# A change to a kernel

A Trainium2 kernel in raw Bass. Each change is traced through the code before it is run; then its result is given, and at the end why.

## The inputs

From the reference program:

~~~python
D_MODEL = 1024
BATCH = 1
SEQ = 1024
DEPTH = 2
CTX_LEN = 256
GRID_W = 64
F32 = jnp.float32
GLA_HEADS = 4
GLA_DK = 64
GLA_DV = 64
GLA_GATE_RANK = 16
GLA_GATE_NORM = 16.0
GLA_CHUNK = 64
DIFF_HEADS = 4
DIFF_DH = 32
DIFF_DV = 2 * DIFF_DH
SWA_HEADS = 8
SWA_KV_HEADS = 2
SWA_Q_PER_KV = SWA_HEADS // SWA_KV_HEADS
SWA_DH = 64
WINDOW = 128
BLOCK = 128
ROPE_BASE = 10000.0
GLA_QK_W = GLA_HEADS * GLA_DK
GLA_V_W = GLA_HEADS * GLA_DV
DIFF_QK_W = DIFF_HEADS * 2 * DIFF_DH
DIFF_V_W = DIFF_HEADS * DIFF_DV
SWA_Q_W = SWA_HEADS * SWA_DH
SWA_KV_W = SWA_KV_HEADS * SWA_DH
IN_SPLITS = (GLA_QK_W, GLA_QK_W, GLA_V_W, GLA_V_W, GLA_GATE_RANK, GLA_GATE_RANK,
             DIFF_QK_W, DIFF_QK_W, DIFF_V_W, SWA_Q_W, SWA_KV_W, SWA_KV_W)
IN_WIDTH = 2 * GLA_QK_W + 2 * GLA_V_W + 2 * GLA_GATE_RANK + 2 * DIFF_QK_W + DIFF_V_W + SWA_Q_W + 2 * SWA_KV_W
MIX_WIDTH = GLA_V_W + DIFF_V_W + SWA_Q_W
FFN_HIDDEN = ((8 * D_MODEL // 3 + 255) // 256) * 256
def setup_inputs(seed: int = 0) -> dict:
    key = jax.random.key(seed)
    ks = jax.random.split(key, 20)
    D = D_MODEL
    def nrm(k, shape, s):
        return jax.random.normal(k, shape, F32) * s
    return {
        'x': nrm(ks[0], (BATCH, SEQ, D), 1.0),
        'c': nrm(ks[1], (BATCH, D), 1.0),
        'ctx': nrm(ks[2], (BATCH, CTX_LEN, D), 1.0),
        'c_ctx': nrm(ks[3], (D,), 1.0),
        'w_ada': nrm(ks[4], (DEPTH, D, 6 * D), 0.5 * D ** -0.5),
        'b_ada': nrm(ks[5], (DEPTH, 6 * D), 0.02),
        'w_in': nrm(ks[6], (DEPTH, D, IN_WIDTH), D ** -0.5),
        'w_gla_gate': nrm(ks[7], (DEPTH, 2, GLA_GATE_RANK, GLA_QK_W), GLA_GATE_RANK ** -0.5),
        'b_gla_gate': nrm(ks[8], (DEPTH, 2, GLA_QK_W), 0.1),
        'gla_norm_g': 1.0 + nrm(ks[9], (DEPTH, GLA_DV), 0.02),
        'diff_lambda': nrm(ks[10], (DEPTH, 4, DIFF_DH), 0.1),
        'diff_norm_g': 1.0 + nrm(ks[11], (DEPTH, DIFF_DV), 0.02),
        'swa_sink': nrm(ks[12], (DEPTH, SWA_HEADS), 0.5),
        'w_out': nrm(ks[13], (DEPTH, MIX_WIDTH, D), MIX_WIDTH ** -0.5 * DN_BETA),
        'ln_g': 1.0 + nrm(ks[14], (DEPTH, 2, D), 0.02),
        'ln_b': nrm(ks[15], (DEPTH, 2, D), 0.02),
        'w_ffn_gate': nrm(ks[16], (DEPTH, D, FFN_HIDDEN), D ** -0.5),
        'w_ffn_up': nrm(ks[17], (DEPTH, D, FFN_HIDDEN), D ** -0.5),
        'w_ffn_down': nrm(ks[18], (DEPTH, FFN_HIDDEN, D), FFN_HIDDEN ** -0.5 * DN_BETA),
    }
def setup_inputs(seed=0):
    import zlib
    import numpy as np
    out = dict(_drawn_inputs(seed))
    spreads = {}
    factors = {'ctx': 5.035,
     'b_ada': 4.993,
     'w_gla_gate': 7.588,
     'b_gla_gate': 8.0,
     'gla_norm_g': 51.24,
     'diff_lambda': 8.0,
     'diff_norm_g': 44.266,
     'swa_sink': 200.0}
    for name, (base, spread) in spreads.items():
        noise = np.random.default_rng([zlib.crc32(name.encode()), seed]).standard_normal(out[name].shape)
        drawn = base * np.exp(spread * noise) if base else spread * noise
        out[name] = __import__('jax').numpy.asarray(drawn.astype(out[name].dtype))
    for name, factor in factors.items():
        out[name] = (out[name] * factor).astype(out[name].dtype)
    return out
~~~

## The kernel

This version passes the check below. Parts that the changes do not touch are left out, as marked.

~~~python
import math
from contextlib import ExitStack
import concourse.bass as bass
import concourse.mybir as mybir
F32 = mybir.dt.float32
F32R = mybir.dt.float32r
I32 = mybir.dt.int32
ALU = mybir.AluOpType
ACT = mybir.ActivationFunctionType
AX = mybir.AxisListType
P = 128
LAYERS = 2
D = 1024
KT = D // P
N_CTX, N_LAT = 256, 1024
T = N_CTX + N_LAT
CTX_TILES, LAT_TILES = N_CTX // P, N_LAT // P
TILES = CTX_TILES + LAT_TILES
BANK = 512
# ... lines 20 to 36 left out
NCH = T // CH
LEVELS = [64, 32, 16, 8, 4, 2, 1]
DIFF_HEADS, DIFF_DH = 4, 32
SWA_HEADS, SWA_Q_PER_KV, SWA_DH = 8, 4, 64
SWA_KEYS = N_CTX + 3 * P
# ... lines 42 to 56 left out
        self.r, self.units, self.before = r, units, before
# ... lines 58 to 76 left out
    def sem(name):
        return nc.alloc_semaphore(phase + name)
# ... lines 79 to 85 left out
        sb, ps, sem = allocators(nc, ctx, "ada_")
# ... lines 87 to 134 left out
def norm_tiles(nc, t, res, kind, layer, tiles, last):
    with nc.cleanup_on_exit(), ExitStack() as ctx:
        sb, ps, sem = allocators(nc, ctx, f"norm_{kind}{layer}_")
# ... lines 138 to 153 left out
        gate = sb(nm + "gate", [P, 2, D]) if post else None
# ... lines 155 to 157 left out
        scale = sb(nm + "scale", [P, 2, KT])
# ... lines 159 to 229 left out
        def _(sp):
# ... lines 231 to 235 left out
            def step(i, r, live):
# ... lines 237 to 242 left out
                if has_chunk(i, r - MUL, live, MUL):
                    u = r - MUL
                    l, cols = chunk(i, u)
                    bias = t["b_ada"][l:l + 1, cols].to_broadcast([2, BANK])
                    if not isinstance(i, int) or chunk_count(i, u) > 2:
                        wait_apart(sp, row_done, chunk_count(i, u) - 2, sp_passed)
                    sp.dma_start(aB[:, u % 2, :], bias).then_inc(bias_in[u % 2], 16)
# ... lines 250 to 307 left out
        def _(dve):
            if attn:
                for k in range(KT):
                    dve.wait_ge(wo_hi, k + 1)
                    dve.tensor_tensor(wolo[:, k, :], staging[k % NS], wohi[:, k, :].bitcast(F32), ALU.subtract).then_inc(wo_lo, 1)
            dve.wait_ge(const_in, const_loads)
            if modulated:
                dve.tensor_scalar(scale[:, streams[0]:2, :], scale[:, streams[0]:2, :], 1.0, None, ALU.add).then_inc(one_plus, 1)
# ... lines 316 to 327 left out
            def step(i, r, live):
                if post and live(SUM):
# ... lines 330 to 338 left out
                    dve.tensor_tensor(h[:, s, :], y, gate[:, stream(i, u), :], ALU.mult).then_inc(gated, 1)
# ... lines 340 to 372 left out
        def _(act):
# ... lines 374 to 381 left out
            def normalize(i, u, j, dst):
                s = u % 2
                act.wait_ge(mv_done[j], count(i, u))
                act.activation(sd[:, s, j:j + 1], mv[:, s, j, 1:2], ACT.Sqrt, bias=eps[:, 0:1]).then_inc(sd_done[j], 1)
# ... lines 386 to 388 left out
                act.activation(dst[:, s, :], h[:, s, :], ACT.Identity, scale=rstd[:, s, j:j + 1], bias=nmu[:, s, j:j + 1]).then_inc(normed[j], 1)
            def step(i, r, live):
# ... lines 391 to 395 left out
                if modulated and live(SPLIT):
                    u, s = r - SPLIT, (r - SPLIT) % 2
                    act.wait_ge(turned, count(i, u))
                    for k in range(KT):
                        m = act.activation(x[:, s, k * P:(k + 1) * P], TR[:, s, k, :], ACT.Identity,
                                           scale=scale[:, stream(i, u), k:k + 1], bias=shift[:, stream(i, u), k:k + 1])
# ... lines 402 to 408 left out
        def _(pool):
            pool.memset(eps[:, :], EPS).then_inc(eps_set, 1)
            for st in streams:
                if modulated:
                    for dst, at in ((shift, next_mod[1]), (scale, next_mod[2])):
                        pool.dma_start(dst[:, st, :], t["mod"][next_mod[0], 1 - st, at * D:(at + 1) * D].rearrange("(k p) -> p k", p=P)).then_inc(const_in, 16)
                if post:
                    pool.dma_start(gate[:, st, :], t["mod"][layer, 1 - st:2 - st, gate_at * D:(gate_at + 1) * D].to_broadcast([P, D])).then_inc(const_in, 16)
# ... lines 417 to 420 left out
            def step(i, r, live):
                if attn and live(0):
                    s = r % 2
                    pool.wait_ge(mix_hi, count(i, r))
                    pool.tensor_tensor(mlo[:, s, :, :], mix[:, 0, :, :], mhi[:, s, :, :].bitcast(F32), ALU.subtract).then_inc(mix_lo, 1)
# ... lines 426 to 429 left out
                if modulated and live(SPLIT):
# ... lines 431 to 433 left out
                    pool.tensor_tensor(ulo[:, :, at], x[:, s, :].rearrange("p (k n) -> p k n", k=KT), uhi[:, :, at].bitcast(F32), ALU.subtract).then_inc(u_lo, 1)
            stagger(pool, step)
def input_projection(nc, t, res, layer):
    with nc.cleanup_on_exit(), ExitStack() as ctx:
        sb, ps, sem = allocators(nc, ctx, f"in{layer}_")
# ... lines 439 to 484 left out
        def _(pool):
# ... lines 486 to 491 left out
            def split(n, i, s, first):
                pool.wait_ge(w_hi, n + 1)
                pool.tensor_tensor(wlo[:, s, :, :], raw[:, s, :].rearrange("p (k n) -> p k n", k=KT),
                                   whi[:, s, :, :].bitcast(F32), ALU.subtract).then_inc(w_ready, 1)
# ... lines 496 to 552 left out
        def _(dve):
            dve.wait_ge(rope_in, 32)
            def rope(n, i, s, table, first=False):
                m = n - PLAIN_TILES + 1
                x = stage[:, s, N_CTX:T]
                wait_apart(dve, evacuated, (n + 1) * NCHK, passed)
                dve.stream_shuffle(swap[:, s, :], x, MASK).then_inc(swapped, 1)
                dve.wait_ge(swapped, m)
                dve.tensor_tensor(x, x, cos[:, table, :], ALU.mult).then_inc(cos_done, 1)
                dve.tensor_tensor(swap[:, s, :], swap[:, s, :], sin[:, table, :], ALU.mult).then_inc(sin_done, 1)
                dve.wait_ge(cos_done, m)
                dve.wait_ge(sin_done, m)
                dve.tensor_tensor(x, x, swap[:, s, :], ALU.add).then_inc(roped, 1)
                dve.wait_ge(roped, m)
                if not first:
                    dve.wait_ge(stored_hl[s], (i - PLAIN_TILES // 2) * 32)
                dve.tensor_copy(shi[:, s, :], stage[:, s, :]).then_inc(out_hi, 1)
                dve.wait_ge(out_hi, m)
                dve.tensor_tensor(slo[:, s, :], stage[:, s, :], shi[:, s, :].bitcast(F32), ALU.subtract).then_inc(out_lo, 1)
            for s in range(2):
                rope(PLAIN_TILES + s, PLAIN_TILES // 2, s, 0, True)
            for lo, hi, table in ((T_DQ // 2 + 1, T_SQ // 2, 0), (T_SQ // 2, pairs, 1)):
                with dve.Fori(lo, hi) as i:
                    for s in range(2):
                        rope(i * 2 + s, i, s, table)
            rope(IN_TILES - 1, pairs, 0, 1)
def gated_linear_attention(nc, t, res, layer):
    with nc.cleanup_on_exit(), ExitStack() as ctx:
        sb, ps, sem = allocators(nc, ctx, f"gla{layer}_")
        nm = f"gla{layer}_"
        ident = res["ident"]
        H, STEPS, RING = 4, 5, 3
        NS = H * STEPS
        HALF = P // 2
        PAIRS = NCH // 2
        BACK = [1, 0] + list(range(NCH - 1, 1, -1))
        zs = sb(nm + "z", [P, T])
        wg = sb(nm + "wg", [P, 4, 2, HALF])
        lv = sb(nm + "levels", [P, 2 + len(LEVELS), P], F32R)
        ghi = sb(nm + "ghi", [P, NCH, 4 * P], F32R)
        glo = sb(nm + "glo", [P, NCH, 4 * P], F32R)
        kq = sb(nm + "kq", [P, 2, 2, T])
        E = sb(nm + "E", [P, 2, 2, T])
        X = sb(nm + "X", [P, RING, T])
        XAB = sb(nm + "XAB", [P, 2, 2, T])
        A = sb(nm + "A", [P, 2, NCH, P])
        V = sb(nm + "V", [P, NCH, 2 * P])
        KT_ = sb(nm + "KeT", [P, NCH, P])
        S = sb(nm + "S", [P, 2, NCH, HALF])
        dec = sb(nm + "dec", [P, 2, NCH])
        masks = sb(nm + "masks", [P, 10, HALF], I32)
        out = sb(nm + "out", [P, 2, T])
        go = sb(nm + "go", [P, 2, T])
        zero = sb(nm + "zero", [P, BANK], F32R)
        normg = sb(nm + "normg", [P, 1])
        block_mean = sb(nm + "block_mean", [P, P])
        eps = sb(nm + "eps", [P, 1])
        sd = sb(nm + "sd", [P, 2, 2 * NCH])
        rs = sb(nm + "rs", [P, 2, 2 * NCH])
        U = ps(nm + "unit", [P, 2, 3 * BANK])
        DP = ps(nm + "dist", [P, 2, BANK])
        load = {n: sem(f"gla_{n}_in") for n in ("z", "w", "lv", "v", "mask", "go", "g", "bm")}
        kq_in = [sem(f"kq_in{s}") for s in range(2)]
        tables, tables_set = 2 + len(LEVELS), sem("tables_set")
# ... lines 617 to 622 stand in the diff
        silu_done, gate_ready, squared, rs_done, og_done, stored = (
# ... lines 624 to 631 stand in the diff
            order.append(name)
            taker.append((engine, takes))
        for g in range(NS):
            h, p = divmod(g, STEPS)
            if p == 0:
                if h:
                    plan(("output", h - 1), "act", 1)
                plan(("keys", h), "act", 2)
                plan(("diagonal", h), "dve", 1)
            elif p == 1:
                plan(("level", h, 0), "act", 2)
                plan(("states", h), "dve", NCH - 1)
                plan(("level", h, 1), "act", 4)
            else:
                for l in range(2 * p - 2, min(2 * p, len(LEVELS))):
                    plan(("level", h, l), "dve", 2)
                if h == 2 and p == 3:
                    plan(("mean", 0), "act", 1)
                if h == 2 and p == 4:
                    plan(("root", 0), "dve", 1)
        for name, engine in ((("output", H - 1), "act"), (("mean", 1), "act"), (("root", 1), "dve")):
            plan(name, engine, 1)
        at = {name: n for n, name in enumerate(order)}
        def taken(name):
            engine = taker[at[name]][0]
            return sum(k for e, k in taker[:at[name] + 1] if e == engine)
        def left(name):
            return sum({"keys": 1, "level": 1, "diagonal": 1, "output": 4}.get(x[0], 0) for x in order[:at[name]])
        def made(name):
            return at[name] + 1
        pieces = [[range(4 * k, min(4 * k + 4, NCH)) for k in range(3)] if g % STEPS == 4 else [range(2 * k, 2 * k + 2) for k in range(PAIRS)]
                  for g in range(NS)]
        first_piece = [sum(len(x) for x in pieces[:g]) for g in range(NS + 1)]
        def levels_of(g):
            h, p = divmod(g, STEPS)
            return [] if p == 0 else list(range(2 * p - 2, min(2 * p, len(LEVELS))))
        def x_before(g):
            return sum(len(levels_of(j)) or 1 for j in range(g))
        def x_count(h, l):
            return x_before(h * STEPS + 1 + l // 2) + l % 2 + 1
        def ab_count(h):
            return x_before(h * STEPS) + 1
        def level_number(h, l):
            return h * len(LEVELS) + l
        def fslot(s, c):
            return U[:, s, c * HALF:(c + 1) * HALF]
        def bslot(s, c):
            return U[:, s, 3 * BANK - T // 2 + c * HALF:3 * BANK - T // 2 + (c + 1) * HALF]
        def chunk(c):
            return slice(c * P, (c + 1) * P)
        def halves(ap, m):
            return ap.rearrange("p (n h m) -> p n h m", h=2, m=m)
        UP, DOWN = slice(0, HALF), slice(HALF, P)
        @block.sync
        def _(sp):
            for base in (0, 64):
                sp.dma_start(zs[base:base + GATE_RANK, :], proj[T_Z * P:T_Z * P + GATE_RANK, 0:T]).then_inc(load["z"], 16)
                rows = slice(T_Z * P + GATE_RANK, T_Z * P + 2 * GATE_RANK)
                sp.dma_start(zs[base + GATE_RANK:base + 2 * GATE_RANK, 1:T], proj[rows, 0:T - 1]).then_inc(load["z"], 16)
                sp.dma_start(zs[base + GATE_RANK:base + 2 * GATE_RANK, 0:1], proj[rows, T - 1:T]).then_inc(load["z"], 16)
            sp.wait_ge(wg_zero, 1)
            for base in (0, 64):
                for d in range(2):
                    sp.dma_start(wg[base + d * GATE_RANK:base + (d + 1) * GATE_RANK, :, d, :],
                                 t["w_gate"][layer, d].rearrange("r (h k) -> r h k", h=H)).then_inc(load["w"], 16)
                    sp.dma_start(wg[base + 32:base + 33, :, d, :], t["b_gate"][layer, d:d + 1, :].rearrange("a (h k) -> a h k", h=H)).then_inc(load["w"], 16)
            sp.dma_start(out[:, :, :], proj[T_GV * P:(T_GV + 2) * P, 0:T].rearrange("(i p) n -> p i n", p=P)).then_inc(load["v"], 16)
            sp.dma_start(X[:, 2, 0:tables * P].rearrange("p (l n) -> p l n", n=P), t["gla_levels"]).then_inc(load["lv"], 16)
            def keys_and_queries(h):
                for rows, a, b in ((UP, T_GK, T_GQ), (DOWN, T_GQ, T_GK)):
                    for which, tile in ((0, a), (1, b)):
                        sp.dma_start(kq[rows, h % 2, which, :], proj[tile * P + h * HALF:tile * P + (h + 1) * HALF, 0:T]).then_inc(kq_in[h % 2], 16)
            keys_and_queries(0)
            keys_and_queries(1)
            sp.dma_start(go[:, :, :], proj[T_GO * P:(T_GO + 2) * P, 0:T].rearrange("(i p) n -> p i n", p=P)).then_inc(load["go"], 16)
            sp.dma_start(masks[:, :, :], t["gla_masks"]).then_inc(load["mask"], 16)
            sp.dma_start(block_mean[:, :], t["block_mean"]).then_inc(load["bm"], 16)
            for half in range(2):
                sp.dma_start(normg[half * 64:(half + 1) * 64, :], t["gla_norm_g"][layer].rearrange("(p a) -> p a", a=1)).then_inc(load["g"], 16)
            for h in range(2, H):
                sp.wait_ge(unit_done, made(("diagonal", h - 2)))
                sp.wait_ge(x_dve, x_count(h - 2, len(LEVELS) - 1))
                sp.wait_ge(x_pool, x_count(h - 2, len(LEVELS) - 1))
                keys_and_queries(h)
            for i in range(2):
                sp.wait_ge(dve_took, taken(("root", i)))
                sp.dma_start(t["mix"][i * P:(i + 1) * P, :], out[:, i, :]).then_inc(stored, 16)
            sp.wait_ge(stored, 32)
        @block.gpsimd
        def _(pool):
            pool.memset(wg[:, :, :, :], 0.0).then_inc(wg_zero, 1)
            pool.wait_ge(wg_zero, 1)
            for n, base in enumerate((0, 64)):
                pool.memset(zs[base + 32:base + 33, :], 1.0).then_inc(ones_set, 1)
                pool.wait_ge(ones_set, n + 1)
            pool.memset(S[:, :, :, :], 0.0).then_inc(zeroed, 1)
            pool.memset(dec[:, :, :], 0.0).then_inc(zeroed, 1)
            pool.memset(eps[:, :], EPS).then_inc(eps_set, 1)
# ... lines 730 to 736 stand in the diff
                if h >= 2:
                    pool.wait_ge(dve_took, taken(("states", h - 2)))
                if h:
                    pool.wait_ge(x_pool, x_before(h * STEPS))
                pool.tensor_copy(dec[UP, h % 2, 1:9], ends[UP, 1:9]).then_inc(dec_done, 1)
                pool.wait_ge(dec_done, 3 * h + 1)
                pool.tensor_copy(dec[DOWN, h % 2, 1:2], ends[DOWN, 0:1]).then_inc(dec_done, 1)
                pool.wait_ge(dec_done, 3 * h + 2)
                pool.tensor_copy(dec[DOWN, h % 2, 2:9], ends[DOWN, 9:2:-1]).then_inc(dec_done, 1)
                pool.wait_ge(dec_done, 3 * h + 3)
            for g in range(NS):
                h, p = divmod(g, STEPS)
                pool.wait_ge(e_done, first_piece[g + 1])
                if p == 0:
                    pool.wait_ge(kq_in[h % 2], 64 * (h // 2 + 1))
                    if h >= 2:
                        pool.wait_ge(unit_done, made(("output", h - 2)))
                    decays(h)
                    pool.tensor_tensor(XAB[:, h % 2, 1, :], E[:, g % 2, 1, :], kq[:, h % 2, 0, :], ALU.mult).then_inc(x_pool, 1)
                for l in levels_of(g):
                    m, v = LEVELS[l], level_number(h, l)
                    if v >= RING:
                        pool.wait_ge(unit_done, made(("level",) + divmod(v - RING, len(LEVELS))))
                    pool.tensor_tensor(halves(X[:, v % RING, :], m)[:, :, 0, :], halves(E[:, g % 2, l % 2, :], m)[:, :, 0, :],
                                       halves(kq[:, h % 2, 0, :], m)[:, :, 0, :], ALU.mult).then_inc(x_pool, 1)
        @block.tensor
        def _(pe):
            pe.wait_ge(load["z"], 96)
            pe.wait_ge(load["w"], 128)
# ... lines 766 to 772 stand in the diff
                                   wg[rows, :, :, :].rearrange("p h d k -> p (h d k)"), start=True, stop=True)
                mm.then_inc(logits, 1)
            pe.wait_ge(load["v"], 16)
            n = 0
            for i in range(2):
                for c0 in range(0, NCH, 4):
                    if n >= 2:
                        pe.wait_ge(v_copied, n - 1)
                    for c in range(c0, min(c0 + 4, NCH)):
                        mm = pe.transpose(DP[:, n % 2, (c - c0) * P:(c - c0 + 1) * P], out[:, i, chunk(c)], ident[:, :])
                    mm.then_inc(v_turned, 1)
                    n += 1
            pe.wait_ge(v_copied, 6)
            pe.wait_ge(tables_set, 2)
            def distances(g, k):
                if g >= NS or k >= len(pieces[g]):
                    return
                h, p = divmod(g, STEPS)
                w = P if p == 4 else 2 * P
                q = first_piece[g] + k
                if q >= 2:
                    pe.wait_ge(e_done, q - 1)
                for a, c in enumerate(pieces[g][k]):
                    if g == 0:
                        pe.wait_ge(glo_done, c // 2 + 1)
                    piece = DP[:, q % 2, a * w:(a + 1) * w]
                    table = lv[:, :, :].rearrange("p l n -> p (l n)")[:, 2 * p * P:2 * p * P + w]
                    pe.matmul(piece, ghi[:, c, chunk(h)], table, start=True, stop=False)
                    mm = pe.matmul(piece, glo[:, c, chunk(h)], table, start=False, stop=True)
                mm.then_inc(d_done, 1)
            def slot(name):
                n = at[name]
                if n >= 2:
                    pe.wait_ge(act_took if taker[n - 2][0] == "act" else dve_took, taken(order[n - 2]))
                return n % 2
            def keys(h):
                s = slot(("keys", h))
                pe.wait_ge(x_dve, ab_count(h))
                pe.wait_ge(x_pool, ab_count(h))
                for c in range(NCH):
                    if c == 8:
                        pe.wait_ge(bank_left, left(("keys", h)) + 1)
                    pe.transpose(fslot(s, c), XAB[UP, h % 2, 1, chunk(c)], ident[UP, UP])
                    mm = pe.transpose(bslot(s, c), XAB[DOWN, h % 2, 0, chunk(c)], ident[DOWN, DOWN])
                    if c == 1:
                        mm.then_inc(bank_left, 1)
                mm.then_inc(unit_done, 1)
            def diagonal(h):
                s = slot(("diagonal", h))
                for c in range(PAIRS):
                    if c == 4:
                        pe.wait_ge(bank_left, left(("diagonal", h)) + 1)
                    for rows, c_ in ((UP, c), (DOWN, c + PAIRS)):
                        mm = pe.matmul(U[:, s, chunk(c_)], kq[rows, h % 2, 0, chunk(c_)], kq[rows, h % 2, 1, chunk(c_)], start=True, stop=True)
                    if c == 2:
                        mm.then_inc(bank_left, 1)
                mm.then_inc(unit_done, 1)
            def states(h):
                s = slot(("states", h))
                pe.wait_ge(act_took, taken(("keys", h)))
                for j in range(NCH - 1):
                    for rows, c in ((UP, j), (DOWN, BACK[j])):
                        mm = pe.matmul(U[rows, s, j * HALF:(j + 1) * HALF], KT_[:, c, rows], V[:, c, h * HALF:(h + 1) * HALF], start=True, stop=True)
                mm.then_inc(unit_done, 1)
            def level(h, l):
# ... lines 838 to 841 left out
                for c in range(NCH):
                    x = X[:, v % RING, chunk(c)]
# ... lines 844 to 850 left out
            def output(h):
# ... lines 852 to 855 left out
                for t0, tn in ((0, BANK), (BANK, BANK), (2 * BANK, T - 2 * BANK)):
                    pe.matmul(U[:, s, t0:t0 + tn], zero[:, 0:P], zero[:, 0:tn], start=True, stop=False, skip_group_check=True)
                fence = left(("output", h))
                for k in range(NCH):
                    f, b = k, (k + PAIRS) % NCH
                    if f in (4, 8):
                        pe.wait_ge(bank_left, fence + (1 if f == 4 else 3))
                    if f > 0:
                        mm = pe.matmul(U[rows, s, chunk(f)], S[UP, h % 2, f, :], XAB[UP, h % 2, 0, chunk(f)],
# ... lines 865 to 868 left out
                        pe.wait_ge(bank_left, fence + (2 if b == 0 else 4))
                    if b != 1:
                        mm = pe.matmul(U[rows, s, chunk(b)], S[DOWN, h % 2, BACK.index(b), :], XAB[DOWN, h % 2, 1, chunk(b)],
                                       start=False, stop=False, skip_group_check=True)
                        if b in (7, 9):
                            mm.then_inc(bank_left, 1)
                for c in range(NCH):
                    mm = pe.matmul(U[rows, s, chunk(c)], V[:, c, h * HALF:(h + 1) * HALF], A[:, h % 2, c, :], start=False, stop=True, skip_group_check=True)
                mm.then_inc(unit_done, 1)
            def mean(i):
                s = slot(("mean", i))
                pe.wait_ge(squared, i + 1)
                for c in range(NCH):
                    mm = pe.matmul(U[:, s, 2 * c:2 * c + 2], square[:, chunk(c)], block_mean[:, 0:P:HALF], start=True, stop=True)
                mm.then_inc(unit_done, 1)
            def root(i):
                s = slot(("root", i))
                pe.wait_ge(rs_done, i + 1)
                for c in range(NCH):
                    for half, rows in enumerate((UP, DOWN)):
                        spread = rs[:, i, 2 * c + half:2 * c + half + 1].to_broadcast([P, HALF])
                        mm = pe.matmul(U[rows, s, chunk(c)], spread, ident[:, :], start=True, stop=True)
                mm.then_inc(unit_done, 1)
            for g in range(2):
                for k in range(len(pieces[g])):
                    distances(g, k)
            pe.wait_ge(load["bm"], 16)
            for g in range(NS):
                h, p = divmod(g, STEPS)
                distances(g + 2, 0)
                distances(g + 2, 1)
                if p == 0:
                    if h:
                        output(h - 1)
                    distances(g + 2, 2)
                    keys(h)
                    distances(g + 2, 3)
                    diagonal(h)
                elif p == 1:
                    level(h, 0)
                    distances(g + 2, 2)
                    states(h)
                    distances(g + 2, 3)
                    level(h, 1)
                else:
                    level(h, 2 * p - 2)
                    distances(g + 2, 2)
                    distances(g + 2, 3)
                    if p < 4:
                        level(h, 2 * p - 1)
                    if h == 2 and p == 3:
                        mean(0)
                    if h == 2 and p == 4:
                        root(0)
                distances(g + 2, 4)
            output(H - 1)
            mean(1)
            root(1)
        @block.scalar
# ... lines 928 to 941 stand in the diff
                q = first_piece[g] + k
                act.wait_ge(d_done, q + 1)
                if k == 0 and g >= 2:
                    act.wait_ge(x_dve, x_before(g - 1))
                    act.wait_ge(x_pool, x_before(g - 1))
                    if (g - 2) % STEPS == 0:
                        act.wait_ge(dec_done, 3 * ((g - 2) // STEPS + 1))
                c0, n = pieces[g][k][0], len(pieces[g][k])
                if g % STEPS == 4:
                    act.activation(E[:, g % 2, 0, c0 * P:(c0 + n) * P], DP[:, q % 2, 0:n * P], ACT.Exp, scale=1.0 / GATE_NORM).then_inc(e_done, 1)
                else:
                    act.activation(E[:, g % 2, :, c0 * P:(c0 + n) * P].rearrange("p l (c n) -> p c l n", n=P),
                                   DP[:, q % 2, :].rearrange("p (c l n) -> p c l n", c=2, l=2), ACT.Exp, scale=1.0 / GATE_NORM).then_inc(e_done, 1)
            def take_output(h):
                act.wait_ge(unit_done, made(("output", h)))
                rows = slice(HALF * (h % 2), HALF * (h % 2) + HALF)
                act.activation(out[rows, h // 2, :], U[rows, at[("output", h)] % 2, 0:T], ACT.Copy, scale=0.125).then_inc(act_took, 1)
            def take_keys(h):
                s = at[("keys", h)] % 2
                act.wait_ge(unit_done, made(("keys", h)))
                if h:
                    act.wait_ge(unit_done, made(("states", h - 1)))
                act.copy(KT_[:, :, UP], U[:, s, 0:T // 2].rearrange("p (c n) -> p c n", n=HALF)).then_inc(act_took, 1)
                act.copy(KT_[:, :, DOWN], U[:, s, 3 * BANK - T // 2:3 * BANK].rearrange("p (c n) -> p c n", n=HALF)).then_inc(act_took, 1)
            def take_level(h, l):
                m, s = LEVELS[l], at[("level", h, l)] % 2
                act.wait_ge(unit_done, made(("level", h, l)))
                act.wait_ge(dve_took, taken(("diagonal", h)))
                f = U[:, s, 0:T // 2].rearrange("p (c n) -> p c n", n=HALF)
                b = U[:, s, 3 * BANK - T // 2:3 * BANK].rearrange("p (c n) -> p c n", n=HALF)
                for n in range(HALF // m):
                    lo, hi, cols = slice(2 * m * n, 2 * m * n + m), slice(2 * m * n + m, 2 * m * n + 2 * m), slice(m * n, m * n + m)
                    act.copy(A[lo, h % 2, :, hi], f[lo, :, cols]).then_inc(act_took, 1)
                    act.copy(A[hi, h % 2, :, lo], b[hi, :, cols]).then_inc(act_took, 1)
            def take_mean(i):
                act.wait_ge(unit_done, made(("mean", i)))
                act.activation(sd[:, i, :], U[:, at[("mean", i)] % 2, 0:2 * NCH], ACT.Sqrt, bias=eps[:, 0:1]).then_inc(act_took, 1)
            def squares(i):
                act.wait_ge(act_took, taken(("output", 2 * i + 1)))
# ... lines 981 to 986 stand in the diff
            for g in range(NS):
                h, p = divmod(g, STEPS)
                exponential(g + 2, 0)
                exponential(g + 2, 1)
                if p == 0 and h:
                    take_output(h - 1)
                if p == 1:
                    take_level(h, 0)
                exponential(g + 2, 2)
                if p == 0:
                    take_keys(h)
                exponential(g + 2, 3)
                if p == 1:
                    take_level(h, 1)
                if h == 2 and p == 1:
                    squares(0)
                if h == 2 and p == 3:
                    act.wait_ge(eps_set, 1)
                    take_mean(0)
                exponential(g + 2, 4)
                if h == 0 and p == 4:
                    act.wait_ge(load["go"], 16)
                    act.activation(go[:, :, :], go[:, :, :], ACT.Silu).then_inc(silu_done, 1)
            take_output(H - 1)
            squares(1)
            take_mean(1)
        @block.vector
        def _(dve):
            dve.wait_ge(load["lv"], 16)
            dve.tensor_copy(lv[:, :, :], X[:, 2, 0:tables * P].rearrange("p (l n) -> p l n", n=P)).then_inc(tables_set, 1)
# ... lines 1017 to 1028 stand in the diff
                    k = min(4, NCH - c0)
# ... lines 1030 to 1035 stand in the diff
                h, p = divmod(g, STEPS)
                ls = levels_of(g)
                if k >= max(1, len(ls)):
                    return
                dve.wait_ge(e_done, first_piece[g + 1])
                if p == 0:
                    dve.wait_ge(kq_in[h % 2], 64 * (h // 2 + 1))
                    if h >= 2:
                        dve.wait_ge(unit_done, made(("output", h - 2)))
                    dve.tensor_tensor(XAB[:, h % 2, 0, :], E[:, g % 2, 0, :], kq[:, h % 2, 1, :], ALU.mult).then_inc(x_dve, 1)
                else:
                    l = ls[k]
                    m, v = LEVELS[l], level_number(h, l)
                    if v >= RING:
                        dve.wait_ge(unit_done, made(("level",) + divmod(v - RING, len(LEVELS))))
                    dve.tensor_tensor(halves(X[:, v % RING, :], m)[:, :, 1, :], halves(E[:, g % 2, l % 2, :], m)[:, :, 1, :],
                                      halves(kq[:, h % 2, 1, :], m)[:, :, 1, :], ALU.mult).then_inc(x_dve, 1)
            def take_diagonal(h):
                s = at[("diagonal", h)] % 2
                dve.wait_ge(unit_done, made(("diagonal", h)))
                if h >= 2:
                    dve.wait_ge(unit_done, made(("output", h - 2)))
                dve.scalar_tensor_tensor(A[:, h % 2, :, :], U[:, s, 0:T].rearrange("p (c n) -> p c n", n=P), 2.0,
                                         ident[:, :].rearrange("p (a n) -> p a n", a=1).to_broadcast([P, NCH, P]), ALU.mult, ALU.mult).then_inc(dve_took, 1)
            def take_states(h):
                s, r = at[("states", h)] % 2, h % 2
                dve.wait_ge(unit_done, made(("states", h)))
                dve.wait_ge(dec_done, 3 * (h + 1))
                if h >= 2:
                    dve.wait_ge(unit_done, made(("output", h - 2)))
                for j in range(NCH - 1):
                    if j:
                        dve.wait_ge(dve_took, taken(("states", h)) - NCH + 1 + j)
                    dve.scalar_tensor_tensor(S[:, r, j + 1, :], S[:, r, j, :], dec[:, r, j:j + 1], U[:, s, j * HALF:(j + 1) * HALF],
                                             ALU.mult, ALU.add).then_inc(dve_took, 1)
            def take_level(h, l):
                m, s = LEVELS[l], at[("level", h, l)] % 2
                name = ("level", h, l)
                dve.wait_ge(unit_done, made(name))
                dve.wait_ge(act_took, taken(("level", h, 1)))
                shape = [P, NCH, HALF // m, m]
                for d in range(2):
                    dve.wait_ge(dve_took, taken(name) - 2 + d)
                    data = U[:, s, 0:T // 2] if d == 0 else U[:, s, 3 * BANK - T // 2:3 * BANK]
                    mask = masks[:, 2 * (l - 2) + d:2 * (l - 2) + d + 1, :].rearrange("p a (n m) -> p a n m", m=m).to_broadcast(shape)
                    dve.copy_predicated(A[:, h % 2, :, :].rearrange("p c (n a m) -> p c n a m", a=2, m=m)[:, :, :, 1 - d, :], mask,
                                        data.rearrange("p (c n m) -> p c n m", c=NCH, m=m)).then_inc(dve_took, 1)
            def gate_output(i):
                dve.wait_ge(act_took, taken(("output", 2 * i + 1)))
                dve.wait_ge(squared, i + 1)
                dve.wait_ge(gate_ready, 1)
                dve.tensor_tensor(out[:, i, :], out[:, i, :], go[:, i, :], ALU.mult).then_inc(og_done, 1)
            def reciprocals(i):
                dve.wait_ge(act_took, taken(("mean", i)))
                dve.reciprocal(rs[:, i, :], sd[:, i, :]).then_inc(rs_done, 1)
            def take_root(i):
                dve.wait_ge(unit_done, made(("root", i)))
                dve.wait_ge(og_done, i + 1)
                dve.tensor_tensor(out[:, i, :], out[:, i, :], U[:, at[("root", i)] % 2, 0:T], ALU.mult).then_inc(dve_took, 1)
            weigh(0, 0)
# ... lines 1096 to 1126 left out
def sliding_window_attention(nc, t, res, layer, tiles):
    with nc.cleanup_on_exit(), ExitStack() as ctx:
        sb, ps, sem = allocators(nc, ctx, f"swa{layer}_")
# ... lines 1130 to 1132 left out
        LAG, RING, PTS = 2, 3, 3
        VT = TILES + 1
        scale = SWA_DH ** -0.5
# ... lines 1136 to 1142 left out
        bias = sb(nm + "bias", [P, 3, SWA_KEYS])
# ... lines 1144 to 1198 left out
        def _(pool):
            pool.dma_start(vT[:, :], t["proj"][T_SV * P:(T_SV + 1) * P, :]).then_inc(v_in, 16)
            pool.dma_start(sink[:, :], t["swa_sink"][layer:layer + 1, :].to_broadcast([P, H])).then_inc(sink_in, 16)
            pool.dma_start(bias[:, :, :], t["swa_bias"].rearrange("a p n -> p a n")).then_inc(bias_in, 16)
# ... lines 1203 to 1265 left out
        def _(act):
# ... lines 1267 to 1269 left out
            def exponential(n, j):
# ... lines 1271 to 1276 left out
                act.activation(pr[:, n % RING, j, 0:keys], sneg[:, u % 2, 0:keys], ACT.Exp, bias=neg[:, n % RING, j:j + 1],
                               scale=-1.0, accum_out=den[:, n % RING, j:j + 1]).then_inc(exp_done, 1)
# ... lines 1279 to 1284 left out
            def sink_weight(n):
                act.wait_ge(sarg_done, n + 1)
                act.activation(es[:, n % RING, :], sarg[:, n % RING, :], ACT.Exp).then_inc(es_done, 1)
# ... lines 1288 to 1315 left out
        def _(dve):
            dve.wait_ge(sink_in, 16)
            dve.tensor_scalar(nsink[:, :], sink[:, :], -1.0, None, ALU.mult).then_inc(nsink_done, 1)
            for g, (a, n) in enumerate(VG):
                dve.wait_ge(v_hi, g + 1)
                dve.tensor_tensor(Vhl[:, a:a + n, :, 1, :], TR[:, g % 2, 0:n * P].rearrange("p (c g f) -> p c g f", g=2, f=SWA_DH),
                                  Vhl[:, a:a + n, :, 0, :].bitcast(F32), ALU.subtract).then_inc(v_lo, 1)
            dve.wait_ge(nsink_done, 1)
            dve.wait_ge(bias_in, 16)
            def shift(n, j):
# ... lines 1326 to 1334 left out
                dve.tensor_tensor_reduce(sneg[:, u % 2, 0:keys], SC[:, u % 2, 256:256 + keys], bias[:, variant(tile), 0:keys], -scale,
# ... lines 1336 to 1349 left out
            def low(m, c):
                x = first_turn[m] + c
                dve.wait_ge(hi_done, x + 1)
                dve.tensor_tensor(plo[:, x % PTS, :], TR[:, x % 2, :], phi[:, x % PTS, :].bitcast(F32), ALU.subtract).then_inc(lo_done, 1)
# ... lines 1354 to 1371 left out
def differential_attention(nc, t, res, layer, tiles):
    with nc.cleanup_on_exit(), ExitStack() as ctx:
        sb, ps, sem = allocators(nc, ctx, f"diff{layer}_")
# ... lines 1375 to 1380 left out
        scale = DIFF_DH ** -0.5
# ... lines 1382 to 1403 left out
        E = sb(nm + "e", [P, 2, 2, T])
# ... lines 1405 to 1453 left out
        def _(pe):
# ... lines 1455 to 1503 left out
            for i in range(2):
                pe.wait_ge(sq_done, i + 1)
                for a, n in KEYCH:
                    n = min(n, tn - a)
                    if n > 0:
                        mm = pe.matmul(SC[:, i, a:a + n], block_mean[:, :], E[:, 0, i, a:a + n], start=True, stop=True)
                mm.then_inc(mean_done, 1)
        @block.scalar
        def _(act):
# ... lines 1513 to 1516 left out
            act.activation(lexp[:, :], lsum[:, :], ACT.Exp).then_inc(lam_exp, 1)
            act.wait_ge(eps_set, 1)
            def step(i, r, live):
                keys = (CTX_TILES if is_ctx(i) else TILES) * P
                def exponentials(c):
# ... lines 1522 to 1524 left out
                    act.activation(E[:, r % 2, c, 0:keys], SC[:, c, 0:keys], ACT.Exp, bias=ng[:, c:c + 1], scale=scale,
# ... lines 1526 to 1544 left out
            for i in range(2):
                act.activation(E[:, 0, i, 0:tn], oT[:, i, t0:t0 + tn], ACT.Square).then_inc(sq_done, 1)
            for i in range(2):
                act.wait_ge(mean_done, i + 1)
                act.activation(E[:, 1, i, 0:tn], SC[:, i, 0:tn], ACT.Sqrt, bias=eps[:, 0:1]).then_inc(rms_done, 1)
        @block.gpsimd
        def _(pool):
# ... lines 1552 to 1558 left out
            def step(i, r, live):
                keys = (CTX_TILES if is_ctx(i) else TILES) * P
                if live(1):
# ... lines 1562 to 1567 left out
                    pool.tensor_scalar(W[:, u % 2, 0:keys], E[:, u % 2, 0, 0:keys], rden[:, u % 2, 0:1], 1.0, ALU.mult, ALU.mult).then_inc(w0_done, 1)
            stagger(pool, step)
        @block.vector
        def _(dve):
# ... lines 1572 to 1576 left out
            dve.reduce_sum(lsum[:, :], lprod[:, :, :], AX.X).then_inc(lam, 1)
            dve.wait_ge(lam_exp, 1)
            dve.tensor_tensor(ldiff[:, :], lexp[:, 1:2], lexp[:, 0:1], ALU.subtract).then_inc(lam, 1)
# ... lines 1580 to 1582 left out
            def step(i, r, live):
                keys = (CTX_TILES if is_ctx(i) else TILES) * P
                for c in range(2):
                    if live(0):
                        n = 2 * (done(i, r) - 1) + c + 1
                        dve.wait_ge(scores, n)
                        dve.reduce_max(mx[:, c:c + 1], SC[:, c, 0:keys], AX.X).then_inc(max_done, 1)
                        dve.wait_ge(max_done, n)
                        dve.tensor_scalar(ng[:, c:c + 1], mx[:, c:c + 1], -scale, None, ALU.mult).then_inc(neg_done, 1)
# ... lines 1592 to 1597 left out
                if live(1):
# ... lines 1599 to 1601 left out
                    dve.scalar_tensor_tensor(W[:, b, 0:keys], E[:, b, 1, 0:keys], r1[:, b:b + 1], W[:, b, 0:keys], ALU.mult, ALU.add).then_inc(w_done, 1)
# ... lines 1603 to 1608 left out
            for i in range(2):
                o = oT[:, i, t0:t0 + tn]
                dve.wait_ge(rms_done, i + 1)
                dve.reciprocal(E[:, 1, i, 0:tn], E[:, 1, i, 0:tn]).then_inc(inv_done, 1)
                dve.wait_ge(inv_done, i + 1)
                dve.scalar_tensor_tensor(o, o, g1[:, 0:1], E[:, 1, i, 0:tn], ALU.mult, ALU.mult).then_inc(normed, 1)
def swiglu(nc, t, res, layer, chunks):
    with nc.cleanup_on_exit(), ExitStack() as ctx:
        sb, ps, sem = allocators(nc, ctx, f"ffn{layer}_")
# ... lines 1618 to 1630 left out
        GT = ps(nm + "gate", [P, 3, BANK])
# ... lines 1632 to 1691 left out
        def _(pool):
            pool.memset(Y[:, :, :], 0.0).then_inc(y_zero, 1)
            def split(g, j):
                pool.wait_ge(w_hi, g * 6 + j + 1)
                pool.tensor_tensor(wlo[:, j % 3, :], raw[:, j % 3, :], whi[:, j % 3, :].bitcast(F32), ALU.subtract).then_inc(w_ready, 1)
            def hidden(g, f):
                for c, (t0, tn) in enumerate(chunks):
# ... lines 1699 to 1702 left out
                    pool.tensor_tensor(hlo[:, f, t0:t0 + tn], hf[:, c, 0:tn], hhi[:, f, t0:t0 + tn].bitcast(F32), ALU.subtract).then_inc(hid_ready, 1)
# ... lines 1704 to 1761 left out
def build(nc, t):
    with ExitStack() as outer:
        outer.enter_context(nc.allow_non_contiguous_dma(reason="columns of modulation and gate biases: a few KB"))
# ... lines 1765 to 1798 left out
def constants():
# ... lines 1800 to 1810 left out
    for which, dim in enumerate((DIFF_DH, SWA_DH)):
# ... lines 1812 to 1832 left out
    bias = np.zeros((3, P, SWA_KEYS), f)
    left, right = bias[:, :, N_CTX:N_CTX + P], bias[:, :, N_CTX + 2 * P:]
# ... lines 1835 to 1838 left out
    out["swa_bias"] = bias
# ... lines 1840 to 1880 left out
~~~

## The check

Each version is built for the chip and then run in the instruction-level simulator with its race detector on. The run must end, and the outputs must be finite and agree with the reference within bounds. A version can fail by a data race, a semaphore race, a deadlock, NaN or inf, wrong values, a read of memory that it has not written, or a refusal by the build. The simulator fills memory that was never written with NaN and refuses most reads of bytes that still belong to an earlier tile. The race detector takes semaphore waits and drains, with what follows from them, as order. Queue order serves between TensorE's matmuls and transposes, except in the row-tile case below; on another engine it does not order a compute instruction's write after an earlier compute instruction's read, whatever the distance. It also counts as data races, when nothing orders them, two engines on one PSUM bank and 32-partition quadrant, reads included; two matmuls from different row tiles of one tiling mode into one bank and quadrant; and two Pool instructions in which different Q7 cores both read or both write the same 16 partitions, the cores being counted from each operand's start partition. A wait on an engine's compute instruction covers its earlier compute instructions. Most reads of SBUF or PSUM bytes last written under another tensor's name are refused, padding included.

## Change 1, to the kernel above

~~~diff
--- before.py
+++ after.py
@@ -617,6 +617,7 @@
         wg_zero, ones_set, zeroed, eps_set = sem("wg_zero"), sem("ones_set"), sem("zeroed"), sem("eps_set")
         logits, abs_done, exp_of_abs, log_done = sem("logits"), sem("abs_done"), sem("exp_of_abs"), sem("log_done")
         g_done, ghi_done, glo_done = sem("g_done"), sem("ghi_done"), sem("glo_done")
+        min_done = sem("min_done")
         v_turned, v_copied = sem("v_turned"), sem("v_copied")
         d_done, e_done, x_dve, x_pool, dec_done = sem("d_done"), sem("e_done"), sem("x_dve"), sem("x_pool"), sem("dec_done")
         unit_done, act_took, dve_took, bank_left = sem("unit_done"), sem("act_took"), sem("dve_took"), sem("bank_left")
@@ -624,8 +625,8 @@
             sem("silu_done"), sem("gate_ready"), sem("squared"), sem("rs_done"), sem("og_done"), sem("stored"))
         block = ctx.enter_context(nc.Block())
         proj = t["proj"]
-        absx = X[:, 0:2, 0:2 * BANK]
-        gate = XAB[:, 0, :, 0:2 * BANK]
+        absx = E[:, :, :, :].rearrange("p a b n -> p (a b n)").rearrange("p (j n) -> p j n", j=PAIRS)
+        gate = XAB[:, :, :, :].rearrange("p a b n -> p (a b n)").rearrange("p (j n) -> p j n", j=PAIRS)
         square = zs
         order, taker = [], []
         def plan(name, engine, takes):
@@ -730,7 +731,7 @@
             pool.wait_ge(zeroed, 2)
             for j in range(PAIRS):
                 pool.wait_ge(ghi_done, j + 1)
-                pool.tensor_tensor(glo[:, 2 * j:2 * j + 2, :], gate[:, j % 2, :].rearrange("p (c n) -> p c n", c=2),
+                pool.tensor_tensor(glo[:, 2 * j:2 * j + 2, :], gate[:, j, :].rearrange("p (c n) -> p c n", c=2),
                                    ghi[:, 2 * j:2 * j + 2, :].bitcast(F32), ALU.subtract).then_inc(glo_done, 1)
             def decays(h):
                 ends = E[:, h * STEPS % 2, 0, :].rearrange("p (c n) -> p c n", n=P)[:, :, P - 1]
@@ -766,7 +767,7 @@
             pe.wait_ge(ones_set, 2)
             for j in range(PAIRS):
                 if j >= 2:
-                    pe.wait_ge(g_done, j - 1)
+                    pe.wait_ge(min_done, j - 1)
                 for half in range(2):
                     rows = slice(64 * half, 64 * half + 33)
                     mm = pe.matmul(U[:, j % 2, half * BANK:(half + 1) * BANK], zs[rows, chunk(2 * j + half)],
@@ -928,14 +929,13 @@
         def _(act):
             for j in range(PAIRS):
                 act.wait_ge(logits, j + 1)
-                if j >= 2:
-                    act.wait_ge(g_done, j - 1)
-                x = absx[:, j % 2, :]
-                act.activation(x, U[:, j % 2, 0:2 * BANK], ACT.Abs).then_inc(abs_done, 1)
+                act.activation(absx[:, j, :], U[:, j % 2, 0:2 * BANK], ACT.Abs).then_inc(abs_done, 1)
+            for j in range(PAIRS):
                 act.wait_ge(abs_done, j + 1)
-                act.activation(x, x, ACT.Exp, scale=-1.0).then_inc(exp_of_abs, 1)
+                act.activation(absx[:, j, :], absx[:, j, :], ACT.Exp, scale=-1.0).then_inc(exp_of_abs, 1)
+            for j in range(PAIRS):
                 act.wait_ge(exp_of_abs, j + 1)
-                act.activation(x, x, ACT.Ln, bias=1.0).then_inc(log_done, 1)
+                act.activation(absx[:, j, :], absx[:, j, :], ACT.Ln, bias=1.0).then_inc(log_done, 1)
             def exponential(g, k):
                 if g >= NS or k >= len(pieces[g]):
                     return
@@ -981,6 +981,7 @@
                 if i:
                     act.wait_ge(unit_done, made(("mean", i - 1)))
                 act.activation(square[:, :], out[:, i, :], ACT.Square).then_inc(squared, 1)
+            act.wait_ge(g_done, PAIRS)
             for g in range(2):
                 for k in range(len(pieces[g])):
                     exponential(g, k)
@@ -1017,12 +1018,8 @@
             dve.wait_ge(zeroed, 2)
             dve.tensor_copy(zero[:, :].rearrange("p (c n) -> p c n", n=HALF), S[:, 0, 0:BANK // HALF, :]).then_inc(tables_set, 1)
             for j in range(PAIRS):
-                dve.wait_ge(log_done, j + 1)
-                if j >= 2:
-                    dve.wait_ge(glo_done, j - 1)
-                dve.scalar_tensor_tensor(gate[:, j % 2, :], U[:, j % 2, 0:2 * BANK], 0.0, absx[:, j % 2, :], ALU.min, ALU.subtract).then_inc(g_done, 1)
-                dve.wait_ge(g_done, j + 1)
-                dve.tensor_copy(ghi[:, 2 * j:2 * j + 2, :], gate[:, j % 2, :].rearrange("p (c n) -> p c n", c=2)).then_inc(ghi_done, 1)
+                dve.wait_ge(abs_done, j + 1)
+                dve.tensor_scalar(gate[:, j, :], U[:, j % 2, 0:2 * BANK], 0.0, None, ALU.min).then_inc(min_done, 1)
             n = 0
             for i in range(2):
                 for c0 in range(0, NCH, 4):
@@ -1030,6 +1027,12 @@
                     dve.wait_ge(v_turned, n + 1)
                     dve.tensor_copy(V[:, c0:c0 + k, i * P:(i + 1) * P], DP[:, n % 2, 0:k * P].rearrange("p (c f) -> p c f", f=P)).then_inc(v_copied, 1)
                     n += 1
+            for j in range(PAIRS):
+                dve.wait_ge(min_done, j + 1)
+                dve.wait_ge(log_done, j + 1)
+                dve.tensor_tensor(gate[:, j, :], gate[:, j, :], absx[:, j, :], ALU.subtract).then_inc(g_done, 1)
+                dve.wait_ge(g_done, j + 1)
+                dve.tensor_copy(ghi[:, 2 * j:2 * j + 2, :], gate[:, j, :].rearrange("p (c n) -> p c n", c=2)).then_inc(ghi_done, 1)
             def weigh(g, k):
                 if g >= NS:
                     return
~~~

### Trace

Step 1. The hunks in order.
- 617: a new semaphore `min_done`.
- 624: `absx` moves from `X[:, 0:2, ...]` to a flat view of `E`; `gate` moves from `XAB[:, 0, ...]` to a flat view of `XAB`. Each has `PAIRS` rows.
- 730: Pool's `glo` reads `gate[:, j, :]` instead of slot `j % 2`.
- 766: PE reuses logits slots of `U` on `min_done` instead of `g_done`.
- 928: ACT runs Abs, Exp and Ln as three loops, without `g_done` waits.
- 981: ACT waits `g_done >= PAIRS` before the first exponential.
- 1017: DVE's first loop only takes min into `gate`; the waits on `log_done` and `glo_done` leave it.
- 1030: after the V copies, DVE subtracts in place and makes `ghi`.

Step 2. Shapes. T = 1280. `chunk(c)` takes P columns and `zs` has T, and `V` is `[P, NCH, 2 * P]`, so NCH = 10 and PAIRS = 5. `E` and `XAB` hold 2·2·1280 = 5120 fp32 per partition, and 5120/5 = 1024 = 2·BANK. Row j covers flat 1024j to 1024j+1023; j = 4 ends at 5119. Both rearranges act on contiguous axes. `gate[:, j, :].rearrange("p (c n) -> p c n", c=2)` gives [128, 2, 512], the shape of `ghi[:, 2j:2j+2, :]`. No SBUF tensor is added.

Step 3. Operand legality. `dve.tensor_scalar(gate[:, j, :], U[:, j % 2, 0:2 * BANK], 0.0, None, ALU.min)` has one PSUM input and an fp32 SBUF output; the Vector engine may take one PSUM tensor input. The later `tensor_tensor` has both inputs in SBUF at partition 0, so both start in one quadrant. Its output is exactly its first input, with no shifted overlap. ACT reads PSUM or `E` and writes `E`. All are legal.

Step 4. Is PSUM slot reuse ordered? Trip j = 0: PE writes slot 0 and raises `logits` to 1; ACT Abs 0 reads it and `abs_done` becomes 1; DVE waits `abs_done >= 1`, reads, and `min_done` becomes 1. Trip j = 2: PE waits `min_done >= 1`, and min 0 came after Abs 0, so both readers of slot 0 have finished. Meanwhile Abs 1 uses slot 1, in other banks. Trip j = 4: PE waits `min_done >= 3`, so min 2 and Abs 2 are over. Can Abs and min meet on one bank? Min j waits Abs j, and Abs j+2 needs `logits >= j+3`, whose matmul needed min j. No bank is shared at one time.

Step 5. Progress of the three queues. PE's logits need DVE's mins; DVE's mins need ACT's Abs; Abs needs only `logits`. Before its mins DVE waits for the `lv` load and `zeroed >= 2`, which Pool raises before its `glo` loop. After the mins, DVE goes to V copies, waiting `v_turned` from 1 to 6. PE turns V straight after the logits, with `v_copied >= n - 1`: n = 2 needs 1, n = 5 needs 4. The copies raise it in order to 6. PE then passes `v_copied >= 6` and `tables_set >= 2`, and `distances(0, 0)` needs `glo_done >= 1`. DVE, past its V copies, produces `g_done` and `ghi_done` without asking anything of PE again. ACT finishes all Ln with nothing required of DVE other than freeing the slots. So `g_done` reaches 5, and ACT's new wait is met. No cycle.

Step 6. ACT's in-place chain. Exp j waits `abs_done >= j + 1` and Ln j waits `exp_of_abs >= j + 1`, each raised only by ACT in order. Row 0 gets Abs, Exp, Ln with a wait between each; row 4 gets counts of 5. Each read sees finished bytes, and Abs writes row j of `E` under that name before anything reads it.

Step 7. DVE's second loop. At j = 0 it waits `min_done >= 1` and `log_done >= 1`, then subtracts; at j = 4 both are 5. The copy to `ghi` waits `g_done >= j + 1`. The value is min(z,0) − ln(1+exp(−|z|)), the same expression as the removed `scalar_tensor_tensor` with `ALU.min, ALU.subtract`. Semaphore units match: one increment per trip.

Step 8. Could the first exponentials overwrite `absx`? `exponential(0, 0)` writes `E[:, 0, :, 0:256]`, touching flat 0–255 and 1280–1535, hence rows 0 and 1. Its `d_done >= 1` implies only `glo_done >= 1`, so row 1 could still be unread by DVE on that chain alone. `act.wait_ge(g_done, PAIRS)` stands before the call, so all five subtractions have read `absx`; they followed every Ln write. `exponential(1, k)` in the other half of `E` is covered too.

Step 9. Overwriting `gate`. At g = 0 DVE writes `XAB[:, 0, 0, :]` (flat 0–1279, rows 0 and 1), and Pool writes `XAB[:, 0, 1, :]` (flat 1280–2559, rows 1 and 2). The readers are DVE's `ghi` copies and Pool's `glo`; Pool's queue order would not order a write after its own earlier read. Both writers wait `e_done >= first_piece[1]` = 5. Piece 4 needs `d_done >= 5`, whose matmul waited `glo_done >= c // 2 + 1` = 5 at c = 9; `glo` 4 waited `ghi_done >= 5`. All reads are therefore complete. The h = 1 half comes later still.

Step 10. The removed `glo_done` wait protected the two-slot `gate`; each row is now written by one j. Pool's `glo` 0 reads row 0 while DVE subtracts in row 1: disjoint. Pool reads row j after `ghi_done >= j + 1`, which follows the subtraction.

Step 11. Later uses of `U`, `DP` and `X`. The first unit, `keys(0)`, has no slot wait, but PE already passed `glo_done >= 5`, following DVE's mins and, through them, ACT's Abs reads. `DP` is free after `v_copied >= 6`. `X` slots 0 and 1 now have no early user; level products write both halves before PE reads them. Slot 2 holds the tables, copied before `tables_set` reaches 1, which PE passed before any `e_done`.

Step 12. Semaphore safety. `min_done` is raised only by DVE and awaited by PE and DVE; `g_done` is raised only by DVE and awaited by DVE and ACT. No other increment can meet these waits. The names are distinct, and only one more semaphore is added.

Step 13. Weighing. No fault is found. The riskiest access is the exponentials writing `E` over rows DVE has yet to subtract, closed by `act.wait_ge(g_done, PAIRS)`; the next is Pool's write of `XAB` over `gate`, closed by `pool.wait_ge(e_done, first_piece[g + 1])`. The unseen lines of `level` and `output` do not bear on the moved buffers' first phase. The forecast is a pass.

Verdict before the run: it passes the check (chance of passing: 94 in 100).

### Result

The version passed the check. It also gave the right result on a Trainium2 chip.

## Why change 1 passed

A near version failed with a data race:

~~~text
RaceCondition: Single-core race (core 0)
WRITE(gla0_E) without proper synchronization with prior op READ(gla0_E) which is DVE instruction #147, but this WRITE is only synchronized with DVE instructions through #146.
Prior Instruction I-3891 : DVE TensorTensor wait:S[gla0_log_done]>=2 out=[dt.float32@gla0_XAB_set+1024:[[5120, 128], [1, 1024]]] in=[dt.float32@gla0_XAB_set+1024:[[5120, 128], [1, 1024]], dt.float32@gla0_E_set+1024:[[5120, 128], [1, 1024]]] op=AluOpType.subtract  update:S[gla0_g_done]++1
[cut]
~~~

From that version to this one:

~~~diff
--- before.py
+++ after.py
@@ -982,4 +982,5 @@
                     act.wait_ge(unit_done, made(("mean", i - 1)))
                 act.activation(square[:, :], out[:, i, :], ACT.Square).then_inc(squared, 1)
+            act.wait_ge(g_done, PAIRS)
             for g in range(2):
                 for k in range(len(pieces[g])):
~~~

The easiest break is `absx` living in `E`, which the exponentials soon overwrite. `exponential(0, 0)` writes `E[:, 0, :, 0:256]`, flat 0–255 and 1280–1535, so rows 0 and 1 of `absx`. Its `d_done >= 1` carries only `glo_done >= 1`, hence the subtraction of row 0; DVE may still be reading row 1. `act.wait_ge(g_done, PAIRS)` stands before the first exponential and orders all five subtractions first.

The near version lacks just that line. Its message names a WRITE of `gla0_E` against DVE's TensorTensor, which waits `gla0_log_done` >= 2 and reads `gla0_E_set+1024`: the j = 1 subtraction, row 1. The write is synchronized only through DVE #146, and the read is #147. The writing instruction is cut; likely it is `exponential(0, 0)`.

The deciding rule, from the check and this message: a write needs a semaphore chain from every earlier read of the same bytes by another engine. The Trainium skill's overview likewise says the engines run independently and synchronize only through semaphores.

The XAB side is closed by `pool.wait_ge(e_done, first_piece[g + 1])` and DVE's equal wait, through `glo_done >= 5`.

The trace in hindsight. Step 8 decided it: it named rows 0 and 1, the chain that reaches only `glo_done >= 1`, and the wait that closes it; the near version's message confirms the row 1 read. The counts recompute: 5120/5 = 1024, five pieces at g = 0, `c // 2 + 1` = 5 at c = 9. No conclusion is false, though step 9's list of `gate` readers leaves out DVE's in-place subtraction, which the `ghi` copy behind `g_done` covers. The pass settles the checker's side of the doubts in steps 4, 5 and 9, and the chip run gave the right result. Step 11 leaned on `level`, whose lines are partly left out.

To carry over. When scratch is moved into a buffer that a later phase overwrites piece by piece, check that the first overwrite waits for every reader of the scratch rows it touches, since a chain through the first piece may cover only the first row.
